# A change to a kernel

A Trainium2 kernel in raw Bass. Each change is traced through the code before it is run; then its result is given, and at the end why.

## The inputs

From the reference program:

~~~python
D_MODEL = 2048
BATCH = 1
SEQ = 256
DEPTH = 1
N_BRANCHES = 3
POOL_WINDOWS = (2, 4, 8, 16)
N_POOL_GROUPS = 4
POOL_DIM = D_MODEL // 2
POOL_GROUP_DIM = POOL_DIM // N_POOL_GROUPS
CONV_DIM = D_MODEL // 2
CONV_WIDTH = 3
N_HEADS = 8
HEAD_DIM = 128
N_KV_HEADS = 2
GROUP = N_HEADS // N_KV_HEADS
ATTN_DIM = N_HEADS * HEAD_DIM
IDX_HEADS = 16
IDX_DIM = 64
TOPK_MAX = 256
Q_BLOCK = 128
NUM_BUCKETS = 32
MAX_EXACT = NUM_BUCKETS // 2
MAX_DISTANCE = 128
BRANCH_DIM = D_MODEL // 2
MLP_HIDDEN = 4 * D_MODEL
NORM_EPS = 1e-6
IN_SPLITS = (POOL_DIM, CONV_DIM, CONV_DIM, CONV_DIM, ATTN_DIM, N_KV_HEADS * HEAD_DIM,
             N_KV_HEADS * HEAD_DIM, IDX_HEADS * IDX_DIM, IDX_DIM, IDX_HEADS)
IN_WIDTH = sum(IN_SPLITS)
CTX_LEN = 256
GRID_W = 64
ATT_W = (3 * D_MODEL) // 4
N_Q_HEADS = ATT_W // HEAD_DIM
N_KV_HEADS_2 = 4
Q_PER_KV = N_Q_HEADS // N_KV_HEADS_2
KV_W = N_KV_HEADS_2 * HEAD_DIM
FNET_W = D_MODEL // 4
N_FNET_GROUPS = 4
FNET_GROUP = FNET_W // N_FNET_GROUPS
def setup_inputs(seed=0):
    out = dict(first_inputs(seed))
    for name, value in second_inputs(seed + 1).items():
        if name != "x":
            out[name + "_2"] = value
    return out
def setup_inputs(seed=0):
    import zlib
    import numpy as np
    out = dict(_drawn_inputs(seed))
    spreads = {}
    factors = {'ctx_2': 5.758,
     'b_ada_2': 8.0,
     'norm_g_2': 8.0,
     'q_norm_g_2': 8.0,
     'k_norm_g_2': 8.0,
     'final_g_2': 5.563}
    for name, (base, spread) in spreads.items():
        noise = np.random.default_rng([zlib.crc32(name.encode()), seed]).standard_normal(out[name].shape)
        drawn = base * np.exp(spread * noise) if base else spread * noise
        out[name] = __import__('jax').numpy.asarray(drawn.astype(out[name].dtype))
    for name, factor in factors.items():
        out[name] = (out[name] * factor).astype(out[name].dtype)
    return out
~~~

## The kernel

This version passes the check below. Parts that the changes do not touch are left out, as marked.

~~~python
import math
from collections import defaultdict
from contextlib import ExitStack
import numpy as np
import concourse.bass as bass
from concourse import mybir
from concourse.alu_op_type import AluOpType as ALU
ACT = mybir.ActivationFunctionType
AX = mybir.AxisListType.X
F32 = mybir.dt.float32
F32R = mybir.dt.float32r
D = 2048
EPS = 1e-6
KC = 2
NRAW = 5
# ... lines 16 to 20 left out
def constants():
# ... lines 22 to 34 left out
    rs = np.tile(np.stack([-si, si], 2).reshape(256, 128), (1, 4))
    rc = rc.reshape(2, 128, 512).transpose(1, 0, 2).reshape(128, 1024)
    rs = rs.reshape(2, 128, 512).transpose(1, 0, 2).reshape(128, 1024)
# ... lines 38 to 41 left out
    cd = np.concatenate([np.cos(b), -np.sin(b)], 1) / math.sqrt(256 * 128)
    f = {"k_ident": np.eye(128), "k_recip": np.tile(1.0 / np.arange(1, 17), (128, 1)), "k_onehot": onehot, "k_cm": cm, "k_rc": rc, "k_rs": rs,
# ... lines 44 to 50 stand in the diff
        self.nkt, self.kt0, self.fresh = nkt, kt0, fresh
        self.w = w.rearrange("(k p) n -> p k n", p=128)[:, wk0:wk0 + nkt, :]
        self.n = sum(c[1] for c in cols)
class Steps:
    def __init__(self, sem):
        self.sem, self.n = sem, 0
    def up(self):
        self.n += 1
        return 1
def job_list(a):
    w_in, w_in2 = a["w_in"][0], a["w_in_2"][0]
# ... lines 62 to 69 stand in the diff
            Job("pool1", "W", "x0", w_in, blk(512), "pool", 1)]
    for b in range(2):
        jobs += [Job(f"cu{b}", "W", "x0", w_in, blk(1024 + 512 * b), "cu", b),
                 Job(f"cc{b}", "W", "x0", w_in, blk(2048 + 512 * b), "cc", b),
                 Job(f"cb{b}", "W", "x0", w_in, blk(3072 + 512 * b), "cb", b)]
    jobs += [Job("q0", "W", "x0", w_in, blk(4096), "copy"), Job("q1", "W", "x0", w_in, blk(4608), "copy")]
# ... lines 76 to 99 left out
    def pa(c):
# ... lines 101 to 104 left out
def program(nc, a, out, scratch_e, scratch_x):
    ctx = ExitStack()
    with ctx:
        ctx.enter_context(nc.allow_low_precision("float32 values are kept in two exact float32r parts"))
        jobs = job_list(a)
        chunks, of, given = [], {}, [0, 0]
        for i, j in enumerate(jobs):
            of[j.name] = j
            j.pair, j.first = i % 2, len(chunks)
            chunks += [(j, k) for k in range(0, j.nkt, KC)]
            j.end = len(chunks)
            j.before = given[j.pair]
            given[j.pair] += RELEASES[j.ep]
            j.after = given[j.pair]
        NQ = len(chunks)
# ... lines 120 to 126 stand in the diff
            ada_after[q].append(n)
            n += 1
        loads = []
        ada_at = {}
        for q in range(NQ):
# ... lines 132 to 135 left out
        pe_at, act_at, dve_at = defaultdict(list), defaultdict(list), defaultdict(list)
        def side(table, q, part, *arg):
            table[q].append((part, arg))
        side(pe_at, 5, "vectors_b")
        side(dve_at, 6, "vectors_b", 0)
        side(act_at, 6, "vectors_b")
        side(dve_at, 7, "vectors_b", 1)
        for u in range(2, 8):
            side(pe_at, u - 1, "turn_x", u)
# ... lines 145 to 150 stand in the diff
        for u in range(12):
            q = of["vw"].end + 1 + 4 * (u // 2)
            if u % 2 == 0:
                side(pe_at, q, "index_dots", u)
            side(act_at, q + 1, "index_relu", u)
            side(dve_at, q + 1 + 2 * (u % 2), "index_sum", u)
        for tt in range(2):
# ... lines 158 to 186 left out
        for tt in range(2):
            side(dve_at, of["wo3"].end + tt, "x1_add", tt)
        for tt in range(2):
# ... lines 190 to 203 left out
        for s, q0, n in ((1, of["wo0"].first + 9, 1), (2, of["kc"].first + 6, 2), (3, of["vc"].first + 7, 2)):
# ... lines 205 to 251 left out
        raw = [sb(f"raw{i}", [128, KC, 512]) for i in range(NRAW)]
# ... lines 253 to 263 left out
        whi, wlo = split_buffers("whi", 64), split_buffers("wlo", 192)
        op0_at = line(64)
        op0h, op0l = sb("op0h", [128, 16, 256], F32R), sb("op0l", [128, 16, 256], F32R)
        op1_at = line(64)
        op1h, op1l = sb("op1h", [128, 16, 256], F32R), sb("op1l", [128, 16, 256], F32R)
        tmp = [sb(f"tmp{i}", [128, 512]) for i in range(6)]
        ident = sb("ident", [128, 128])
        vat = sb("vat", [128, 112])
        vbt = sb("vbt", [128, 114])
        csil = sb("csil", [128, 32])
        abt = sb("abt", [128, 32, 2])
# ... lines 275 to 280 stand in the diff
        stat = sb("stat", [128, 420])
# ... lines 282 to 284 left out
        def bg(name, shape, kb, dt=F32):
            return at(name, shape, big + int(kb * 1024), dt)
        qb = bg("qb", [128, 8, 256], 0)
# ... lines 288 to 296 left out
        mk = bg("mk", [128, 2, 256], 26)
# ... lines 298 to 304 stand in the diff
        yah, yal = bg("yah", [128, 8, 256], 52, F32R), bg("yal", [128, 8, 256], 60, F32R)
        cm = bg("cm", [128, 2, 256], 68)
        oneh = bg("oneh", [128, 384], 70)
        vst = bg("vst", [128, 128], 71.5)
# ... lines 309 to 344 left out
        def col(name, n=2):
            if name not in columns:
                columns[name] = used[0]
                used[0] += n
                assert used[0] <= 420
            return stat[:, columns[name]:columns[name] + n]
        bank = [ctx.enter_context(nc.psum_tensor(f"ps{i}", [128, 512], F32)) for i in range(8)]
        def pair_of(job):
            return bank[2 * job.pair], bank[2 * job.pair + 1]
        def half(ps):
            return ps[:, :].rearrange("p (k t) -> p k t", k=2)
        def sem(name):
            return ctx.enter_context(nc.semaphore("s_" + name))
        s_raw = [sem(f"raw{i}") for i in range(NRAW)]
        s_hi, s_lo, s_pe = sem("chunk_high"), sem("chunk_low"), sem("chunk_done")
        s_pair = [sem("pair0_read"), sem("pair1_read")]
        s_ada, s_adam, s_adav, s_a5 = sem("ada_block"), [sem("gate_summed0"), sem("gate_summed1")], sem("gate_added"), sem("gate_bias")
        s_adaq, s_adaf = sem("ada_quarters"), sem("ada_folded")
# ... lines 363 to 374 stand in the diff
        s_idx, s_idxr, s_idxs, s_mk = sem("index_dots"), sem("index_relu"), sem("index_sum"), sem("mask")
        s_v1 = sem("v1")
        s_winr, s_pwm, s_psc, s_phi, s_plo = sem("pool_window"), sem("pool_weight"), sem("pool_scaled"), sem("pool_high"), sem("pool_operand")
        s_cy, s_chi, s_clo = sem("conv_taps"), sem("conv_high"), sem("conv_operand")
# ... lines 379 to 404 left out
        norm_no = {v: i + 1 for i, v in enumerate(norms)}
        QK = ("kc", "k", "qq0", "qq1", "qq2")
        SILU = ("za0", "za1", "zb", "za2")
        ROWS = ("x0", "ctx", "x1", "x2")
        def norm_col(name, tt):
            w = 4 if name in QK else 1
            c = col(f"n_{name}{tt}", 2 * w)
            return c[:, 0:w], c[:, w:2 * w]
# ... lines 413 to 427 stand in the diff
                                         ("c_2", 16, "l (r c) -> (l r) c"), ("c_ctx_2", 16, "(r c) -> r c")):
                        sp.dma_start(vsu[r0:r0 + n, :], a[name] if pat is None else a[name].rearrange(pat, c=128)).then_inc(s_vb, 16)
                        r0 += n
                    sp.dma_start(vsu[82:114, :], a["b_ada_2"][:, 0:4096].rearrange("l (r c) -> (l r) c", c=128)).then_inc(s_vb, 16)
                if i >= NRAW:
                    was, mm = loads[i - NRAW]
                    if was == "w":
                        sp.wait_ge(s_lo, mm + 1)
                    else:
                        sp.wait_ge(s_ada, mm + 1)
# ... lines 438 to 461 left out
        def _(pool):
            def rstd(name, tt):
                r = norm_no[name, tt]
                dst = norm_col(name, tt)[1]
                pool.wait_ge(s_var, r)
                pool.tensor_tensor(dst, dst, mhalf[:, 0:dst.shape[-1]], ALU.pow).then_inc(s_rstd, 1)
            def ada_sum(j):
                g = gbc[:, 512 * (j - 8):512 * (j - 7)]
                pool.wait_ge(s_ada, 8 * j + 8)
                pool.partition_all_reduce(tmp[4 + j % 2][:, :], tmp[4 + j % 2][:, :], 128, bass.bass_isa.ReduceOp.add).then_inc(s_adam[j % 2], 1)
                pool.wait_ge(s_a5, 32)
                pool.wait_ge(s_adam[j % 2], 1 + (j - 8) // 2)
# ... lines 474 to 481 stand in the diff
            pool.dma_start(gqk[:, 0, :], a["q_norm_g_2"].partition_broadcast(128).rearrange("p a n -> p (a n)")).then_inc(s_gqk, 16)
            pool.dma_start(gqk[:, 1, :], a["k_norm_g_2"].partition_broadcast(128).rearrange("p a n -> p (a n)")).then_inc(s_gqk, 16)
# ... lines 484 to 491 stand in the diff
                           bass.AP(scratch_e.tensor, 8 * SKEW, [[384, 8], [0, 128], [1, 384]])).then_inc(s_skew, 16)
# ... lines 493 to 496 left out
            pool.dma_start(g1b[:, :], a["norm_gains"][0, 1:2, :].partition_broadcast(128).rearrange("p a n -> p (a n)")).then_inc(s_g1b, 16)
            for i in range(4):
                t, c = i // 2, 1024 * (i % 2)
                pool.wait_ge(s_pe, of["g20"].first + 8 + 6 * i)
                pool.dma_start(X[:, t, c:c + 1024], a["x"][0, 128 * t:128 * t + 128, c:c + 1024]).then_inc(s_xr, 16)
            for i in range(4):
                t, c = i // 2, 1024 * (i % 2)
                pool.wait_ge(s_pe, of["g23"].end + 2 * i)
# ... lines 505 to 544 left out
            for i in range(4):
                t, c = i // 2, 1024 * (i % 2)
                pool.wait_ge(s_pe, of["pa0"].first + 4 * i)
# ... lines 548 to 550 left out
            pool.wait_ge(s_pe, of["pa3"].end)
            pool.dma_start(fgb[:, :], a["final_g_2"].partition_broadcast(128)).then_inc(s_fgb, 16)
            ada_sum(11)
            rstd("x3", 0)
            rstd("x3", 1)
# ... lines 556 to 567 stand in the diff
                    for tt in range(2):
                        mm = pe.transpose(bank[4 + kt % 4][:, 128 * tt:128 * tt + 128], x0[:, tt, 128 * kt:128 * kt + 128], ident[:, :])
                    mm.then_inc(s_turn0, 1)
            def turn_x(u):
                s, kp = u // 8, u % 8
                if s == 0:
                    turn_x0(u)
                    return
                src = (None, ctxs, macc, macc)[s]
                ps = bank[4 + u % 4]
                if kp == 0:
                    pe.wait_ge(s_rows, 2 * s)
                if kp >= 4:
                    pe.wait_ge(s_turned, u - 11)
                elif kp == 0 and s == 1:
                    pe.wait_ge(s_ya, 8)
                    pe.wait_ge(s_acol, 1)
                elif s == 2:
                    pe.wait_ge(s_turned, u - 11)
                elif kp == 0 and s == 3:
                    pe.wait_ge(s_qkr, 2)
                for i in range(4):
# ... lines 590 to 595 stand in the diff
            def bias_row():
                pe.wait_ge(s_oneh, 16)
                pe.wait_ge(s_relb, 16)
                pe.wait_ge(s_oper, 8)
                pe.matmul(bank[4][0:8, 0:384], a5[0:32, 0:8], oneh[0:32, :], start=True, stop=True).then_inc(s_erow, 1)
            def ada_fold():
                pe.wait_ge(s_adaq, 16)
                pe.matmul(bank[6][:, 0:256], foldm[:, :], quart[:, :, :, :], start=True, stop=True).then_inc(s_adaf, 1)
            def index_dots(u):
                tt, _, i = units[u]
                nh, nk = (2, 256) if tt else (4, 128)
                if u == 0:
                    pe.wait_ge(s_pair[of["qi0"].pair], of["qi0"].after)
                    pe.wait_ge(s_pair[of["qi1"].pair], of["qi1"].after)
# ... lines 610 to 620 left out
            def pool_weight(g):
# ... lines 622 to 723 left out
            def fourier_d(g):
                pe.wait_ge(s_ftr, g + 1)
                if g:
                    pe.wait_ge(s_fv, g)
                for i in range(2):
# ... lines 729 to 735 stand in the diff
                if job.x in ("x0", "ctx", "x1", "x2"):
                    pe.wait_ge(s_oper, 8 * ("x0", "ctx", "x1", "x2").index(job.x) + k // 2 + 1)
                elif job.x == "pool":
                    pe.wait_ge(s_plo, k // 2 + 1)
                elif job.x == "conv":
                    pe.wait_ge(s_clo, k // 2 + 1)
                elif job.x == "ya":
# ... lines 743 to 753 left out
            def chunk(q, tts=(0, 1), half=None):
                job, k = chunks[q]
                banks = pair_of(job)
                xh, xl = hi_of[job.x], lo_of[job.x]
                h, l = whi[job.mode][q % NSPL], wlo[job.mode][q % NSPL]
                if k == 0 and job.before:
                    pe.wait_ge(s_pair[job.pair], job.before)
                elif job.name == "qi1" and k == 0:
# ... lines 762 to 767 stand in the diff
                    if q == 0:
                        pe.wait_ge((s_lo0, s_lo)[kk], 1)
                        pe.wait_ge((s_oper0, s_oper)[kk], 1)
                    ka, first, last = job.kt0 + k + kk, k + kk == 0, k + kk == job.nkt - 1
# ... lines 772 to 789 left out
                if half == 0:
                    if q == NQ - 1:
                        mm.then_inc(s_o2half, 1)
                elif 1 in tts:
                    mm.then_inc(s_pe, 1)
                elif q == NQ - 1:
                    mm.then_inc(s_o2first, 1)
            def warm(n):
# ... lines 798 to 812 stand in the diff
                    parts[name](*arg)
                chunk(q)
            for q in range(NQ - NSPL, NQ):
                chunk(q, (0,))
            for half in range(2):
                for q in range(NQ - NSPL, NQ):
# ... lines 819 to 824 stand in the diff
                act.wait_ge(s_raw[i], v)
                if q >= NSPL:
                    act.wait_ge(s_pe, q - NSPL + 1)
                act.activation(whi[job.mode][q % NSPL][:, :, 0:job.n], raw[i][:, :, 0:job.n], ACT.Copy).then_inc(s_hi, 1)
            def square(src, junk, name, tt):
                act.activation(junk, src[:, tt, :], ACT.Square, accum_out=norm_col(name, tt)[0]).then_inc(s_sumsq, 1)
            def ctx_square(tt):
                act.wait_ge(s_ctxin[tt], 32)
                if tt:
                    act.wait_ge(s_sumsq, 3)
                square(ctxs, ctxj[:, :], "ctx", tt)
            def x1_square(tt):
                act.wait_ge(s_x1, tt + 1)
                square(X, macc[:, tt, :], "x1", tt)
# ... lines 839 to 848 stand in the diff
                    turn_x0(u)
                    return
                ps, tm = bank[4 + u % 4], tmp[2 + u % 2]
                act.wait_ge(s_turn, u - 7)
                if kp >= 2:
                    act.wait_ge(s_oper, u - 1)
                if u == 8:
                    act.wait_ge(s_acol, 1)
                elif u == 24:
                    act.wait_ge(s_dnsq, 8)
                for j in range(2):
                    kt = 2 * kp + j
                    scale = (None, acol[:, kt, 1:2], vat[:, 32 + kt:33 + kt], acol[:, kt, 0:1])[s]
                    bias = (0.0, abt[:, kt, 1:2], 0.0, abt[:, kt, 0:1])[s]
                    i = act.activation(tm[:, 256 * j:256 * j + 256], ps[:, 256 * j:256 * j + 256], ACT.Identity, bias=bias, scale=scale)
                i.then_inc(s_turned, 1)
            def vectors_b():
                act.wait_ge(s_vbt, 1)
                act.activation(csil[:, :], vbt[:, 50:82], ACT.Sigmoid).then_inc(s_csig, 1)
            def index_relu(u):
# ... lines 869 to 872 left out
            def pool_scale(g):
# ... lines 874 to 876 left out
                for dt in range(2):
                    c = 2 * g + dt
                    act.activation(tmp[5][:, 256 * dt:256 * dt + 256], bank[7][:, 256 * dt:256 * dt + 256], ACT.Copy,
                                   scale=vbt[:, c:c + 1]).then_inc(s_psc, 1)
# ... lines 881 to 894 left out
            def scale_qk(s, tt):
                job, rs = of[QK[s]], norm_col(QK[s], tt)[1]
# ... lines 897 to 912 left out
            def softmax2_exp(h):
                e = h % 2
                for tt in range(2):
# ... lines 916 to 919 left out
                    act.activation(tmp[2 * e + tt][:, :], bank[4 + 2 * e + tt][:, :], ACT.Exp, bias=st[:, 1:2], scale=ATT_SCALE,
                                   accum_out=st[:, 2:3]).then_inc(s_exp2, 1)
            def turn2(h):
                e = h % 2
                for tt in range(2):
                    act.wait_ge(s_tr2, 2 * h + tt + 1)
                    act.activation(tmp[2 * e + tt][:, :], bank[4 + 2 * e + tt][:, :], ACT.Copy).then_inc(s_trr2, 1)
            def values2(h):
                act.wait_ge(s_atv, h + 1)
                act.activation(op1h[:, h, :], tmp[4 + h % 2][:, 0:256], ACT.Copy).then_inc(s_ahi, 1)
            def fourier_t(g):
# ... lines 931 to 935 left out
                act.activation(tmp[4][:, :], bank[6][:, :], ACT.Copy).then_inc(s_ftr, 1)
# ... lines 937 to 948 stand in the diff
            def ep_kk(job, b0, b1):
                act.activation(kt1[:, :, :], half(b0), ACT.Copy).then_inc(s_pair[job.pair], 1)
                act.activation(kid[:, :], b1[:, 0:256], ACT.Copy).then_inc(s_pair[job.pair], 1)
            def ep_vw(job, b0, b1):
                for tt, b in ((0, b0), (1, b1)):
                    act.activation(v1[:, tt, :], b[:, 0:256], ACT.Copy).then_inc(s_v1, 1)
            def ep_pool(job, b0, b1):
                for i, b in ((0, b0), (1, b1)):
                    act.activation(pu[job.arg][:, 2 * i:2 * i + 2, 8:264], half(b), ACT.Copy).then_inc(s_pair[job.pair], 1)
            def ep_cu(job, b0, b1):
                if job.arg:
                    act.wait_ge(s_pair[of["cb0"].pair], of["cb0"].after)
                for i, b in ((0, b0), (1, b1)):
                    act.activation(cu[:, 2 * i:2 * i + 2, :], half(b), ACT.Copy).then_inc(s_pair[job.pair], 1)
# ... lines 963 to 1031 left out
            def ep_qk(job, b0, b1):
                s = QK.index(job.name)
                t1 = (tmp[4], tmp[5]) if s == 0 else (rot[0], rot[1])
                for tt, b in ((0, b0), (1, b1)):
                    ss = norm_col(job.name, tt)[0]
# ... lines 1037 to 1074 left out
            def ep_o2(job, b0, b1):
                c = job.arg
                for tt in range(2):
                    if c == 3 and tt == 1:
                        for i in range(2):
                            act.wait_ge(s_o2v, 8 + i)
                            act.activation(tmp[3][:, 256 * i:256 * i + 256], X2[:, 1, 1536 + 256 * i:1792 + 256 * i], ACT.Square,
                                           accum_out=col("x3_halves")[:, i:i + 1]).then_inc(s_o2sq, 1)
                        break
                    act.wait_ge(s_o2v, 2 * c + tt + 1)
                    act.activation(tmp[2 * (c % 2) + tt][:, :], X2[:, tt, 512 * c:512 * c + 512], ACT.Square,
                                   accum_out=ss_all[:, 2, tt, c:c + 1]).then_inc(s_o2sq, 1)
                if c == 3:
                    act.wait_ge(s_rstd, norm_no["x3", 1])
                    act.wait_ge(s_o2g, 6)
                    x = X2[:, 1, 0:768]
# ... lines 1091 to 1110 stand in the diff
                if q + AHEAD < NQ:
                    high(q + AHEAD)
                if q in ends and ends[q].ep in eps:
                    if q < NQ - 1:
                        act.wait_ge(s_pe, q + 1)
                    eps[ends[q].ep](ends[q], *pair_of(ends[q]))
        @block.vector
# ... lines 1118 to 1124 stand in the diff
                x, h = raw[landed["w", q][0]][:, :, 0:job.n], whi[job.mode][q % NSPL][:, :, 0:job.n]
                v.wait_ge(s_hi, q + 1)
                v.tensor_tensor(wlo[job.mode][q % NSPL][:, :, 0:job.n], x, h.bitcast(F32), ALU.subtract).then_inc(s_lo, 1)
# ... lines 1128 to 1157 left out
            def variance(name, tt, n):
                ss, rs = norm_col(name, tt)
# ... lines 1160 to 1167 left out
            def low_x0(u, j):
                k = 2 * u + j
                v.wait_ge(s_x0hi, k + 1)
                i = v.scalar_tensor_tensor(op0l[:, k, :], bank[4 + k % 4][:, 0:256], vat[:, k:k + 1], op0h[:, k, :].bitcast(F32), ALU.mult, ALU.subtract)
                if j:
                    i.then_inc(s_oper, 1)
                elif u == 0:
                    i.then_inc(s_oper0, 1)
            def turn_x(u):
                if u < 8:
                    low_x0(u, 0)
                    low_x0(u, 1)
                    return
                s, k = u // 8, 2 * (u % 8)
                h, l, x = (op0h, hch)[s == 1][:, k:k + 2, :], (op0l, hcl)[s == 1][:, k:k + 2, :], half(tmp[2 + u % 2])
                if u == 8:
                    v.wait_ge(s_pe, of["b23"].end)
                v.wait_ge(s_turned, u - 7)
# ... lines 1186 to 1191 stand in the diff
                    v.tensor_copy(vbt[:, :], bank[3][:, 128:242]).then_inc(s_vbt, 1)
                else:
# ... lines 1194 to 1196 left out
            def bias_row():
                v.wait_ge(s_erow, 1)
                v.tensor_copy(erow[0:8, :], bank[4][0:8, 0:384]).then_inc(s_erow_v, 1)
            def index_sum(u):
                tt, par, i = units[u]
                nh, nk = (2, 256) if tt else (4, 128)
                s, first = sc[:, tt, 0:nk], u in (0, 8)
# ... lines 1204 to 1222 left out
            def top_rounds(tt, r):
# ... lines 1224 to 1241 left out
            def pool_window(g):
# ... lines 1243 to 1263 left out
            def pool_low(g):
                v.wait_ge(s_phi, g + 1)
                v.tensor_tensor(op1l[:, 2 * g:2 * g + 2, :], half(tmp[5]), op1h[:, 2 * g:2 * g + 2, :].bitcast(F32), ALU.subtract).then_inc(s_plo, 1)
            def conv_taps(b, c):
# ... lines 1268 to 1383 left out
            def values2(h):
# ... lines 1385 to 1395 left out
                v.tensor_tensor(op1l[:, h, :], tm[:, 0:256], op1h[:, h, :].bitcast(F32), ALU.subtract).then_inc(s_att, 1)
            def fourier_d(g):
# ... lines 1398 to 1405 left out
                v.tensor_tensor(tmp[5][:, 0:128], bank[7][:, 0:128], tmp[5][:, 256:384], ALU.add).then_inc(own.sem, own.up())
                v.tensor_tensor(tmp[5][:, 128:256], bank[7][:, 0:128], tmp[5][:, 256:384], ALU.subtract).then_inc(own.sem, own.up())
                v.wait_ge(own.sem, own.n)
# ... lines 1409 to 1420 stand in the diff
            def ep_vw(job, b0, b1):
# ... lines 1422 to 1424 left out
            def ep_cc(job, b0, b1):
# ... lines 1426 to 1429 left out
                for i, b in ((0, b0), (1, b1)):
                    v.tensor_tensor(cz[:, 2 * i:2 * i + 2, 2:258], half(b), cu[:, 2 * i:2 * i + 2, :], ALU.mult).then_inc(s_pair[job.pair], 1)
# ... lines 1432 to 1566 left out
            def ep_o2_last(job, b0, b1):
                v.wait_ge(s_adav, 4)
                tm, x, y = tmp[2], X2[:, 0, 1536:2048], tmp[0]
                pre, rs = norm_col("x3", 0)
# ... lines 1571 to 1592 left out
                v.tensor_scalar(X2[:, 0, 0:1536], X2[:, 0, 0:1536], rs, None, ALU.mult).then_inc(s_fin, 1)
                ss = col("x3_halves")
                pre, rs = norm_col("x3", 1)
                v.wait_ge(s_o2sq, 8)
                v.tensor_scalar(pre, ss[:, 0:1], pre, None, ALU.add).then_inc(own.sem, own.up())
                v.wait_ge(own.sem, own.n)
                v.wait_ge(s_pe, job.end)
                columns(1)
                v.wait_ge(s_o2sq, 9)
                v.tensor_scalar(rs, ss[:, 1:2], pre, 1.0 / D, ALU.add, ALU.mult).then_inc(s_var, 1)
                v.wait_ge(s_rstd, norm_no["x3", 1])
                v.wait_ge(s_o2g, 9)
                v.tensor_scalar(X2[:, 1, 1536:2048], tmp[1][:, :], rs, None, ALU.mult).then_inc(s_fin, 1)
# ... lines 1606 to 1641 stand in the diff
                if q + AHEAD < NQ:
                    low(q + AHEAD)
                    for i in ada_after[q + AHEAD]:
                        ada(i)
                if q == NQ - 1:
                    ep_o2_last(ends[q], *pair_of(ends[q]))
                elif q in ends and ends[q].ep in eps:
                    v.wait_ge(s_pe, q + 1)
# ... lines 1650 to 1669 left out
~~~

## The check

Each version is built for the chip and then run in the instruction-level simulator with its race detector on. The run must end, and the outputs must be finite and agree with the reference within bounds. A version can fail by a data race, a semaphore race, a deadlock, NaN or inf, wrong values, a read of memory that it has not written, or a refusal by the build. The simulator fills memory that was never written with NaN and refuses most reads of bytes that still belong to an earlier tile.

## Change 1, to the kernel above

~~~diff
--- before.py
+++ after.py
@@ -44,7 +44,7 @@
          "k_cs": cs, "k_cd": cd}
     return {n: np.ascontiguousarray(v, dtype=np.float32) for n, v in f.items()}
 RELEASES = {"copy": 2, "kk": 2, "vw": 2, "pool": 2, "cu": 2, "cc": 2, "cb": 2, "gate": 4, "br": 2, "wo": 2, "up": 2, "dn": 2,
-            "qk": 2, "v": 2, "silu": 2, "gate2": 4, "pb": 2, "pa": 2, "o2": 2}
+            "qi": 2, "qk": 2, "v": 2, "silu": 2, "gate2": 4, "pb": 2, "pa": 2, "o2": 2}
 class Job:
     def __init__(self, name, mode, x, w, cols, ep, arg=None, nkt=16, kt0=0, wk0=0, fresh=False):
         self.name, self.mode, self.x, self.cols, self.ep, self.arg = name, mode, x, cols, ep, arg
@@ -62,8 +62,8 @@
     wbr, wg = a["w_branch"][0], a["w_gate"][0]
     def blk(c0):
         return [(c0, 512)]
-    jobs = [Job("qi0", "W", "x0", w_in, blk(5632), "copy", fresh=True),
-            Job("qi1", "W", "x0", w_in, blk(6144), "copy"),
+    jobs = [Job("qi0", "W", "x0", w_in, blk(5632), "qi", fresh=True),
+            Job("qi1", "W", "x0", w_in, blk(6144), "qi"),
             Job("kk", "W", "x0", w_in, [(5120, 256), (6656, 64), (6656, 64)], "kk"),
             Job("vw", "T", "x0", w_in, [(5376, 256), (6720, 16)], "vw"),
             Job("pool0", "W", "x0", w_in, blk(0), "pool", 0),
@@ -120,7 +120,7 @@
         ends = {j.end - 1: j for j in jobs}
         ada_after = defaultdict(list)
         n = 0
-        for q in (list(range(of["qi1"].first + 2, of["vw"].first, 3)) + list(range(of["pool0"].first, NQ, 3)))[:13] + list(range(of["q0"].first + 2, NQ, 3))[:51]:
+        for q in (list(range(of["qi1"].first + 5, of["vw"].first, 3)) + list(range(of["pool0"].first, NQ, 3)))[:13] + list(range(of["q0"].first + 2, NQ, 3))[:51]:
             ada_after[q].append(n)
             n += 1
         for q in list(range(of["ga1"].first + 3, NQ, 3))[:31] + [of["ga1"].first + 99]:
@@ -145,6 +145,17 @@
         for u in range(3, 8):
             side(act_at, u - 2, "turn_x", u)
             side(dve_at, u - 2, "turn_x", u)
+        for tt in range(2):
+            side(act_at, 4 + tt, "x0_square", tt)
+            side(dve_at, 4 + tt, "x0_var", tt)
+        side(dve_at, 7, "x0_diagonal")
+        side(pe_at, 8, "x0_spread")
+        side(dve_at, 9, "x0_spread")
+        side(dve_at, 9, "scale_qi", 0)
+        side(dve_at, 17, "scale_qi", 1)
+        for p in range(8):
+            side(act_at, of["qi1"].first + 2 + p, "x0_high", p)
+            side(dve_at, of["qi1"].first + 3 + p, "x0_low", p)
         side(pe_at, 7, "bias_row")
         side(dve_at, 8, "bias_row")
         units = [(1, par, i) for i in range(4) for par in range(2)] + [(0, par, i) for i in range(2) for par in range(2)]
@@ -275,6 +286,7 @@
         acol = sb("acol", [128, 16, 2])
         quad = sb("quad", [128, 4])
         a5 = tmp[5]
+        spread, diagonal, ones = tmp[4][:, 0:256], tmp[4][:, 256:512], tmp[5][:, 128:256]
         gqk = sb("gqk", [128, 2, 128])
         mhalf = sb("mhalf", [128, 4])
         recip = sb("recip", [128, 16])
@@ -298,7 +310,7 @@
         mx = bg("mx", [128, 16, 256], 28)
         cu = bg("cu", [128, 4, 256], 32)
         pw = bg("pw", [128, 4, 2, 256], 36)
-        junk0 = bg("junk0", [128, 2048], 36)
+        junk0 = bg("junk0", [128, 2048], 14)
         cz = bg("cz", [128, 4, 258], 44)
         gt = [bg(f"gt{i}", [128, 4, 256], 44 + 4 * i) for i in range(2)]
         x0 = bg("x0", [128, 2, 2048], 52)
@@ -363,12 +375,15 @@
         s_acol = sem("ada_columns")
         s_dve = sem("dve_step")
         s_const = sem("pool_constants")
-        s_x = [sem(f"x_rows{i}") for i in range(2)]
+        s_x = [sem(f"x_columns{i}") for i in range(4)]
         s_va, s_vb, s_ident = sem("vectors_a"), sem("vectors_b"), sem("ident")
         s_vst, s_vat, s_vsu, s_vbt, s_csig, s_csil = sem("va_turned"), sem("vat"), sem("vb_turned"), sem("vbt"), sem("c_sigmoid"), sem("c_silu")
         s_cm, s_gqk, s_oneh, s_relb, s_pm, s_pw = sem("cm"), sem("gqk"), sem("oneh"), sem("rel_bias"), sem("recip"), sem("pw")
         s_sumsq, s_var, s_rstd, s_rows = sem("row_squares"), sem("variance"), sem("rstd"), sem("rows_normed")
-        s_x0n, s_x0a, s_o2first = sem("x0_rows_normed"), sem("x0_rows_scaled"), sem("o2_first_rows")
+        s_o2first = sem("o2_first_rows")
+        s_ones, s_diag, s_spread, s_rb = sem("ones"), sem("x0_diagonal"), sem("x0_spread"), sem("x0_spread_read")
+        s_xsum, s_xn, s_xnhi, s_xnop = sem("x0_parts_summed"), sem("x0_normed"), sem("x0_normed_high"), sem("x0_operand")
+        s_hi0 = sem("chunk_high_first")
         s_zero, s_turn0, s_x0hi, s_oper0, s_lo0 = sem("zeros"), sem("x_turned_first"), sem("x0_high"), sem("x_operand_first"), sem("chunk_low_first")
         s_turn, s_turned, s_oper = sem("x_turned"), sem("x_scaled"), sem("x_operand")
         s_skew, s_erow, s_erow_v, s_erow_w, s_bt = sem("bias_copies"), sem("bias_row"), sem("bias_row_read"), sem("bias_row_stored"), sem("bias_table")
@@ -413,15 +428,15 @@
         block = ctx.enter_context(nc.Block())
         @block.sync
         def _(sp):
-            def rows_of(x, tt):
-                return a[x][0, 128 * tt:128 * tt + 128, :]
-            for t in range(2):
-                sp.dma_start(x0[:, t, :], rows_of("x", t)).then_inc(s_x[t], 16)
+            x_columns = a["x"][0].rearrange("(t p) c -> p t c", p=128)
+            def columns_of_x(j):
+                sp.dma_start(x0[:, :, 512 * j:512 * j + 512], x_columns[:, :, 512 * j:512 * j + 512]).then_inc(s_x[j], 16)
+            columns_of_x(0)
             sp.dma_start(ident[:, :], a["k_ident"]).then_inc(s_ident, 16)
-            sp.dma_start(vst[0:64, :], a["norm_gains"].rearrange("l g (r c) -> (l g r) c", c=128)).then_inc(s_va, 16)
-            sp.dma_start(vst[64:112, :], a["b_gate"].rearrange("l g (r c) -> (l g r) c", c=128)).then_inc(s_va, 16)
             for i, (kind, m) in enumerate(loads):
-                if i == 4:
+                if 2 <= i <= 4:
+                    columns_of_x(i - 1)
+                if i == 5:
                     r0 = 0
                     for name, n, pat in (("pool_scale", 8, "l (r c) -> (l r) c"), ("conv_w", 24, "l k (r c) -> (l k r) c"),
                                          ("norm_g_2", 16, "l (r c) -> (l r) c"), ("q_norm_g_2", 1, None), ("k_norm_g_2", 1, None),
@@ -474,8 +489,6 @@
                 pool.tensor_tensor(g, g, tmp[4 + j % 2][:, :], ALU.add).then_inc(s_adav, 1)
             pool.memset(mhalf[:, :], -0.5).then_inc(s_const, 1)
             pool.wait_ge(s_const, 1)
-            rstd("x0", 0)
-            rstd("x0", 1)
             pool.wait_ge(s_raw[0], 16)
             pool.dma_start(oneh[0:32, :], a["k_onehot"]).then_inc(s_oneh, 16)
             pool.dma_start(cm[:, :, :], a["k_cm"].rearrange("p (t s) -> p t s", t=2)).then_inc(s_cm, 16)
@@ -484,8 +497,19 @@
             pool.dma_start(recip[:, :], a["k_recip"]).then_inc(s_pm, 16)
             pool.dma_start(a5[0:32, 0:8], a["rel_bias"]).then_inc(s_relb, 16)
             pool.dma_start(pw[:, :, :, :], a["pool_w"].rearrange("l g (c p) d -> p (l g) c d", p=128)).then_inc(s_pw, 16)
+            rstd("x0", 0)
+            rstd("x0", 1)
             pool.wait_ge(s_erow_v, 1)
             pool.dma_start(bass.AP(scratch_e.tensor, 8 * SKEW, [[384, 8], [1, 384]]), erow[0:8, :]).then_inc(s_erow_w, 16)
+            pool.wait_ge(s_rb, 1)
+            for p in range(8):
+                x = half(tmp[2 + p % 2])
+                pool.wait_ge(s_pe, of["qi1"].first + p + 1)
+                if p >= 2:
+                    pool.wait_ge(s_xnop, p - 1)
+                pool.tensor_tensor(x, op0h[:, 2 * p:2 * p + 2, :].bitcast(F32), op0l[:, 2 * p:2 * p + 2, :].bitcast(F32), ALU.add).then_inc(s_xsum, 1)
+                pool.wait_ge(s_xsum, p + 1)
+                pool.tensor_tensor(x, x, spread.unsqueeze(1).broadcast_to([128, 2, 256]), ALU.mult).then_inc(s_xn, 1)
             pool.wait_ge(s_pe, of["pool1"].first)
             pool.wait_ge(s_erow_w, 16)
             pool.dma_start(bass.AP(scratch_e.tensor, 0, [[SKEW, 8], [513, 128], [1, 384]]),
@@ -556,12 +580,7 @@
         @block.tensor
         def _(pe):
             def turn_x0(u):
-                if u == 1:
-                    pe.wait_ge(s_vat, 1)
-                if u in (2, 3):
-                    pe.wait_ge(s_x0a, 1)
-                else:
-                    pe.wait_ge(s_x0n, (3, 4, 0, 0, 6, 6, 6, 6)[u])
+                pe.wait_ge(s_x[u // 2], 16)
                 if u >= 2:
                     pe.wait_ge(s_oper, u - 1)
                 for kt in (2 * u, 2 * u + 1):
@@ -590,6 +609,11 @@
                     kt, tt = 2 * kp + i // 2, i % 2
                     mm = pe.transpose(ps[:, 128 * i:128 * i + 128], src[:, tt, 128 * kt:128 * kt + 128], ident[:, :])
                 mm.then_inc(s_turn, 1)
+            def x0_spread():
+                pe.wait_ge(s_ones, 1)
+                pe.wait_ge(s_diag, 1)
+                pe.wait_ge(s_oper, 8)
+                pe.matmul(bank[6][:, 0:256], ones, diagonal, start=True, stop=True).then_inc(s_spread, 1)
             def vectors_b():
                 pe.wait_ge(s_vb, 128)
                 pe.transpose(bank[3][:, 128:242], vsu[0:114, :], ident[0:114, 0:114]).then_inc(s_vsu, 1)
@@ -729,7 +753,7 @@
                     x = tmp[4][:, :].rearrange("p (e c t) -> p e c t", e=2, c=2)[:, :, i, :]
                     mm = pe.matmul(bank[7][:, 0:256], cdt[:, i, :], x, start=i == 0, stop=i == 1)
                 mm.then_inc(s_fd, 1)
-            parts = {"turn_x": turn_x, "vectors_b": vectors_b, "bias_row": bias_row, "ada_fold": ada_fold, "index_dots": index_dots, "pool_weight": pool_weight,
+            parts = {"turn_x": turn_x, "x0_spread": x0_spread, "vectors_b": vectors_b, "bias_row": bias_row, "ada_fold": ada_fold, "index_dots": index_dots, "pool_weight": pool_weight,
                      "scores1": scores1, "turn1": turn1, "values1": values1, "turn_x": turn_x,
                      "turn_qk": turn_qk, "scores2": scores2, "turn2": turn2, "values2": values2, "fourier_t": fourier_t, "fourier_d": fourier_d}
             def operand_wait(job, k):
@@ -762,6 +786,8 @@
                     pe.wait_ge(s_vbt, 1)
                 if job.fresh and q:
                     operand_wait(job, k)
+                elif job.name == "kk":
+                    pe.wait_ge(s_xnop, k // 2 + 1)
                 if q:
                     pe.wait_ge(s_lo, q + 1)
                 for kk in range(KC):
@@ -798,15 +824,14 @@
                 for i in range(n):
                     pe.matmul(bank[3][:, 0:256], tmp[0][:, 0:128], tmp[0][:, 0:256], start=True, stop=True)
             pe.wait_ge(s_zero, 1)
-            warm(12)
+            warm(4)
             pe.wait_ge(s_ident, 16)
             pe.wait_ge(s_va, 32)
-            pe.transpose(bank[7][:, 0:112], vst[0:112, :], ident[0:112, 0:112]).then_inc(s_vst, 1)
-            warm(4)
+            pe.transpose(bank[2][:, 0:112], vst[0:112, :], ident[0:112, 0:112]).then_inc(s_vst, 1)
             turn_x(0)
-            warm(1)
+            warm(2)
             turn_x(1)
-            warm(1)
+            warm(2)
             assert not any(pe_at[q] for q in range(NQ - NSPL, NQ))
             for q in range(NQ - NSPL):
                 for name, arg in pe_at[q]:
@@ -819,6 +844,20 @@
                     chunk(q, (1,), half)
         @block.scalar
         def _(act):
+            act.dma_start(vst[0:64, :], a["norm_gains"].rearrange("l g (r c) -> (l g r) c", c=128)).then_inc(s_va, 16)
+            act.dma_start(vst[64:112, :], a["b_gate"].rearrange("l g (r c) -> (l g r) c", c=128)).then_inc(s_va, 16)
+            def high_first(kk):
+                act.wait_ge(s_raw[0], 16)
+                act.activation(whi["W"][0][:, kk, :], raw[0][:, kk, :], ACT.Copy).then_inc((s_hi0, s_hi)[kk], 1)
+            def x0_square(tt):
+                if tt:
+                    act.wait_ge(s_sumsq, 1)
+                for j in range(2):
+                    act.wait_ge(s_x[j], 16)
+                act.activation(junk0[:, 0:1024], x0[:, tt, 0:1024], ACT.Square, accum_out=col("x0_parts")[:, tt:tt + 1]).then_inc(s_sumsq, 1)
+            def x0_high(p):
+                act.wait_ge(s_xn, p + 1)
+                act.activation(op0h[:, 2 * p:2 * p + 2, :], half(tmp[2 + p % 2]), ACT.Copy).then_inc(s_xnhi, 1)
             def high(q):
                 job, k = chunks[q]
                 i, v = landed["w", q]
@@ -839,10 +878,14 @@
             def x2_square(tt):
                 act.wait_ge(s_x2, tt + 1)
                 square(X, macc[:, tt, :], "x2", tt)
+            def turn_x0_part(kt):
+                if kt == 0:
+                    act.wait_ge(s_vat, 1)
+                act.wait_ge(s_turn0, kt + 1)
+                act.activation(op0h[:, kt, :], bank[4 + kt % 4][:, 0:256], ACT.Identity, scale=vat[:, kt:kt + 1]).then_inc(s_x0hi, 1)
             def turn_x0(u):
-                for kt in (2 * u, 2 * u + 1):
-                    act.wait_ge(s_turn0, kt + 1)
-                    act.activation(op0h[:, kt, :], bank[4 + kt % 4][:, 0:256], ACT.Identity, scale=vat[:, kt:kt + 1]).then_inc(s_x0hi, 1)
+                turn_x0_part(2 * u)
+                turn_x0_part(2 * u + 1)
             def turn_x(u):
                 s, kp = u // 8, u % 8
                 if s == 0:
@@ -937,12 +980,12 @@
             def fourier_d(g):
                 act.wait_ge(s_fv, g + 1)
                 act.activation(op1h[:, 12 + g, :], tmp[5][:, 0:256], ACT.Copy).then_inc(s_fhi, 1)
-            parts = {"vectors_b": vectors_b, "ctx_square": ctx_square, "x1_square": x1_square, "x2_square": x2_square, "turn_x": turn_x, "index_relu": index_relu,
+            parts = {"x0_square": x0_square, "x0_high": x0_high, "vectors_b": vectors_b, "ctx_square": ctx_square, "x1_square": x1_square, "x2_square": x2_square, "turn_x": turn_x, "index_relu": index_relu,
                      "pool_scale": pool_scale, "softmax1_exp": softmax1_exp,
                      "turn1": turn1, "values1": values1, "scale_qk": scale_qk, "turn_qk": turn_qk, "softmax2_exp": softmax2_exp, "turn2": turn2,
                      "values2": values2, "fourier_t": fourier_t, "fourier_d": fourier_d, "split_kc": split_kc}
             def ep_copy(job, b0, b1):
-                c = {"qi0": 0, "qi1": 4, "q0": 0, "q1": 4}[job.name]
+                c = {"q0": 0, "q1": 4}[job.name]
                 if job.name == "q0":
                     act.wait_ge(s_idx, 12)
                 act.activation(qb[:, c:c + 2, :], half(b0), ACT.Copy).then_inc(s_pair[job.pair], 1)
@@ -1091,20 +1134,14 @@
                     act.activation(x, x, ACT.Copy, scale=norm_col("x3", 1)[1]).then_inc(s_fina, 1)
             eps = {"copy": ep_copy, "kk": ep_kk, "vw": ep_vw, "pool": ep_pool, "cu": ep_cu, "cb": ep_cb, "gate": ep_gate, "br": ep_br,
                    "wo": ep_wo, "up": ep_up, "dn": ep_dn, "qk": ep_qk, "v": ep_v, "silu": ep_silu, "gate2": ep_gate2, "pa": ep_pa, "o2": ep_o2}
-            for t in range(2):
-                act.wait_ge(s_x[t], 16)
-                if t:
-                    act.wait_ge(s_sumsq, 1)
-                act.activation(junk0[:, 0:1024], x0[:, t, 0:1024], ACT.Square, accum_out=col("x0_parts")[:, t:t + 1]).then_inc(s_sumsq, 1)
-            for i in range(3):
-                high(i)
-                if i == 0:
-                    act.wait_ge(s_vat, 1)
-                turn_x(i)
-                if i == 1:
-                    act.wait_ge(s_rstd, 2)
-                    x = x0[:, 1, 512:1024]
-                    act.activation(x, x, ACT.Copy, scale=norm_col("x0", 1)[1]).then_inc(s_x0a, 1)
+            turn_x0_part(0)
+            high_first(0)
+            turn_x0_part(1)
+            high_first(1)
+            turn_x(1)
+            high(1)
+            turn_x(2)
+            high(2)
             for q in range(NQ):
                 for name, arg in act_at[q]:
                     parts[name](*arg)
@@ -1118,7 +1155,7 @@
         def _(v):
             own = Steps(s_dve)
             def low_first(kk):
-                v.wait_ge(s_hi, 1)
+                v.wait_ge((s_hi0, s_hi)[kk], 1)
                 v.tensor_tensor(wlo["W"][0][:, kk, :], raw[0][:, kk, :], whi["W"][0][:, kk, :].bitcast(F32), ALU.subtract).then_inc((s_lo0, s_lo)[kk], 1)
             def low(q):
                 job = chunks[q][0]
@@ -1186,6 +1223,32 @@
                 v.tensor_copy(h, x).then_inc(own.sem, own.up())
                 v.wait_ge(own.sem, own.n)
                 v.tensor_tensor(l, x, h.bitcast(F32), ALU.subtract).then_inc(s_oper, 1)
+            def x0_var(tt):
+                part, (ss, rs), x = col("x0_parts")[:, tt:tt + 1], norm_col("x0", tt), x0[:, tt, 1024:2048]
+                for j in (2, 3):
+                    v.wait_ge(s_x[j], 16)
+                v.tensor_tensor_reduce(junk0[:, 1024:2048], x, x, 1.0, D * EPS, ALU.mult, ALU.add, ss).then_inc(own.sem, own.up())
+                v.wait_ge(own.sem, own.n)
+                v.wait_ge(s_sumsq, tt + 1)
+                v.tensor_scalar(rs, part, ss, 1.0 / D, ALU.add, ALU.mult).then_inc(s_var, 1)
+            def x0_diagonal():
+                v.wait_ge(s_rstd, 2)
+                for tt in range(2):
+                    op = v.tensor_scalar(diagonal[:, 128 * tt:128 * tt + 128], ident[:, :], norm_col("x0", tt)[1], None, ALU.mult)
+                op.then_inc(s_diag, 1)
+            def x0_spread():
+                v.wait_ge(s_spread, 1)
+                v.tensor_copy(spread, bank[6][:, 0:256]).then_inc(s_rb, 1)
+                v.wait_ge(s_rb, 1)
+            def scale_qi(n):
+                job = of[f"qi{n}"]
+                v.wait_ge(s_pe, job.end)
+                for i, b in enumerate(pair_of(job)):
+                    c = 4 * n + 2 * i
+                    v.tensor_tensor(qb[:, c:c + 2, :], half(b), spread.unsqueeze(1).broadcast_to([128, 2, 256]), ALU.mult).then_inc(s_pair[job.pair], 1)
+            def x0_low(p):
+                v.wait_ge(s_xnhi, p + 1)
+                v.tensor_tensor(op0l[:, 2 * p:2 * p + 2, :], half(tmp[2 + p % 2]), op0h[:, 2 * p:2 * p + 2, :].bitcast(F32), ALU.subtract).then_inc(s_xnop, 1)
             def vectors_b(step):
                 if step == 0:
                     v.wait_ge(s_vsu, 1)
@@ -1409,12 +1472,12 @@
                 v.tensor_tensor(tmp[5][:, 0:256], tmp[5][:, 0:256], zs[:, 12 + g, :], ALU.mult).then_inc(s_fv, 1)
                 v.wait_ge(s_fhi, g + 1)
                 v.tensor_tensor(op1l[:, 12 + g, :], tmp[5][:, 0:256], op1h[:, 12 + g, :].bitcast(F32), ALU.subtract).then_inc(s_four, 1)
-            parts = {"vectors_b": vectors_b, "bias_row": bias_row, "index_sum": index_sum, "top_rounds": top_rounds, "pool_window": pool_window, "pool_low": pool_low, "conv_taps": conv_taps,
+            parts = {"x0_var": x0_var, "x0_diagonal": x0_diagonal, "x0_spread": x0_spread, "scale_qi": scale_qi, "x0_low": x0_low, "vectors_b": vectors_b, "bias_row": bias_row, "index_sum": index_sum, "top_rounds": top_rounds, "pool_window": pool_window, "pool_low": pool_low, "conv_taps": conv_taps,
                      "softmax1_max": softmax1_max, "softmax1_scale": softmax1_scale, "values1": values1, "fold_map": fold_map, "ada_quarters": ada_quarters,
                      "ada_columns": ada_columns, "row_var": row_var, "row_norm": row_norm, "turn_x": turn_x, "x1_add": x1_add, "mlp_add": mlp_add,
                      "turn_qk": turn_qk, "split_kc": split_kc, "rotate": rotate, "softmax2_max": softmax2_max, "softmax2_scale": softmax2_scale, "values2": values2, "fourier_d": fourier_d}
             def ep_copy(job, b0, b1):
-                c = {"qi0": 2, "qi1": 6, "q0": 2, "q1": 6}[job.name]
+                c = {"q0": 2, "q1": 6}[job.name]
                 if job.name == "q0":
                     v.wait_ge(s_idx, 12)
                 v.tensor_copy(qb[:, c:c + 2, :], half(b1)).then_inc(s_pair[job.pair], 1)
@@ -1606,36 +1669,18 @@
                 v.tensor_scalar(X2[:, 1, 768:1536], X2[:, 1, 768:1536], rs, None, ALU.mult).then_inc(s_fin, 1)
             eps = {"copy": ep_copy, "vw": ep_vw, "cc": ep_cc, "cb": ep_cb, "br": ep_br, "wo": ep_wo, "up": ep_up, "dn": ep_dn, "qk": ep_qk,
                    "silu": ep_silu, "pb": ep_pb, "pa": ep_pa, "o2": ep_o2}
-            def x0_var(tt):
-                part, (ss, rs), x = col("x0_parts")[:, tt:tt + 1], norm_col("x0", tt), x0[:, tt, 1024:2048]
-                v.wait_ge(s_x[tt], 16)
-                v.tensor_tensor_reduce(junk0[:, 1024:2048], x, x, 1.0, D * EPS, ALU.mult, ALU.add, ss).then_inc(own.sem, own.up())
-                v.wait_ge(own.sem, own.n)
-                v.wait_ge(s_sumsq, tt + 1)
-                v.tensor_scalar(rs, part, ss, 1.0 / D, ALU.add, ALU.mult).then_inc(s_var, 1)
-            def x0_norm(tt, c0, c1):
-                x = x0[:, tt, c0:c1]
-                v.wait_ge(s_rstd, tt + 1)
-                v.tensor_scalar(x, x, norm_col("x0", tt)[1], None, ALU.mult).then_inc(s_x0n, 1)
             v.memset(tmp[0][:, 0:256], 0.0).then_inc(s_zero, 1)
-            x0_var(0)
-            x0_norm(0, 0, 512)
-            x0_var(1)
-            x0_norm(0, 512, 1024)
+            v.memset(ones, 1.0).then_inc(s_ones, 1)
             v.wait_ge(s_vst, 1)
-            v.tensor_copy(vat[:, :], bank[7][:, 0:112]).then_inc(s_vat, 1)
-            x0_norm(1, 0, 256)
+            v.tensor_copy(vat[:, :], bank[2][:, 0:112]).then_inc(s_vat, 1)
+            low_x0(0, 0)
             low_first(0)
-            x0_norm(1, 256, 512)
-            low_x0(0, 0)
+            low_x0(0, 1)
             low_first(1)
-            low_x0(0, 1)
+            turn_x(1)
             low(1)
-            turn_x(1)
+            turn_x(2)
             low(2)
-            turn_x(2)
-            x0_norm(0, 1024, 2048)
-            x0_norm(1, 1024, 2048)
             for q in range(NQ):
                 for name, arg in dve_at[q]:
                     parts[name](*arg)
~~~

### Trace

1. Hunks in order.
- RELEASES gains "qi": 2; qi0 and qi1 take ep "qi".
- The first ada position moves from `qi1.first + 2` to `+ 5`.
- New sides: x0_square, x0_var, x0_diagonal, x0_spread, scale_qi, x0_high, x0_low.
- spread and diagonal are halves of tmp[4]; ones is tmp[5][:,128:256]; junk0 moves from 36 to 14 KiB.
- Semaphores: four s_x, plus s_ones, s_diag, s_spread, s_rb, s_xsum, s_xn, s_xnhi, s_xnop, s_hi0; s_x0n and s_x0a go.
- Sync loads x by 512 columns; the vst loads go to ScalarE's queue; the vb loads move to i == 5.
- GpSimd issues its early loads before rstd, then renormalises op0 in tmp[2], tmp[3].
- PE transposes raw x0, puts vst in bank[2], multiplies ones by diagonal into bank[6], and waits on s_xnop in kk.
- ScalarE and VectorE get new preambles; ep_copy loses qi0 and qi1.

2. Job positions. Each of qi0, qi1, kk, vw has 16 k-tiles in steps of 2, so 8 chunks: qi0 is 0..7, qi1 8..15, kk 16..23, vw 24..31, pool0 from 32. Ada positions 13, 16, 19, 22 give four instead of five; `[:13]` still fills from pool0, so 13 + 51 = 64 stays.

3. Column loads. `s_x[j]` covers columns 512j..512j+511, that is kt 4j..4j+3, and `pe.wait_ge(s_x[u // 2], 16)` for u = 0, 1 names j = 0, for u = 7 names j = 3. x0_square reads 0:1024 after j 0 and 1; x0_var reads 1024:2048 after 2 and 3. Each semaphore has one DMA, so 16 means landed. Both vst loads share s_va, but the wait is for the full 32.

4. Preamble. Does any engine wait on work behind its own queue? PE turns kt 0..3 into banks 4..7 without an operand wait. ScalarE part 0 follows s_vat and s_turn0 1. VectorE `low_x0(0, 0)` raises s_oper0, `low_x0(0, 1)` raises s_oper to 1. `high_first` raises s_hi0 then s_hi to 1; `low_first` raises s_lo0 then s_lo to 1. Chunk 0 needs these four. PE turn_x(2) stands before chunk 1, after chunk 0, with s_oper 1. VectorE has already finished everything chunk 0 needs before its own turn_x(2). high(1) makes s_hi 2, low(1) makes s_lo 2. No cycle.

5. Raw slot 0 is reloaded at i = 5 after s_lo 1. That is low_first(1), after low_first(0) on the same FIFO engine, and each followed its ScalarE read. The vb loads come before that wait; eight DMAs give the 128 awaited.

6. PSUM in the start-up. vst goes to bank[2], read by VectorE into vat. Warm matmuls use bank[3] and turns use 4..7, so no shared bank. qi1 first touches banks 2 and 3 after s_vbt; VectorE's vat read precedes its vbt copy. Turn u ≥ 2 waits for s_oper u - 1, which follows both readers of the reused banks. For kt 4 in bank 4, s_oper 1 closes the reads of kt 0.

7. Statistics. x0_square(0), (1) raise s_sumsq to 1 and 2; x0_var follows, giving s_var 1, 2. rstd takes norm numbers 1, 2. The GpSimd items ahead of rstd are the memset of mhalf, the s_const and s_raw[0] waits and DMA issues, none dependent on s_diag. The erow wait now follows rstd, so VectorE can pass x0_diagonal at q 7 and reach bias_row at q 8.

8. Can pw race with junk0? pw is 36..44 KiB and is now loaded before the squares; junk0, 8 KiB, is 14..22, so they are disjoint. qb is 0..8 and mk starts at 26. The placements in lines 288 to 296 are left out; the printed lines show no overlap.

9. Spread. PE at q 8 waits for s_ones, s_diag, s_oper 8. ones is [128,128] and diagonal [128,256], so every output row is rstd of token n. The last readers of bank 6's kt 14 precede s_oper 8. ident reaches VectorE through PE's s_ident wait and s_vst. rel_bias writes tmp[5] columns 0..7 and ones holds 128..255. VectorE copies the bank to tmp[4] and waits for s_rb before using it. bias_row's bank 4 is separate.

10. qi epilogues. Raw q times rstd by token equals q of normalised x, since gains are already in op0. scale_qi(0) at q 9 waits for s_pe 8, writes qb slots 0..3 and raises s_pair[0] twice; scale_qi(1) waits for 16, writes 4..7 and raises s_pair[1] twice. These meet RELEASES 2 and kk's and vw's `before`. One PSUM and one SBUF input is legal for VectorE.

11. Renormalisation. p = 0: GpSimd waits for s_pe 9, so chunk 8, the last reader of k-tiles 0 and 1, is done. It adds high and low into tmp[2], waits for s_xsum 1, multiplies by spread, s_xn 1. ScalarE overwrites op0h at q 10, VectorE op0l at q 11. p = 4 needs s_pe 13 and s_xnop 3, so tmp[2]'s use by p = 2 has ended. p = 7 needs s_pe 16 and s_xnop 6. All operands are SBUF, legal for GpSimd, and `s_xsum` orders the same-engine read after write.

12. Does kk see partial data? Chunk 16 waits for s_xnop 1, chunk 20 for 5, chunk 23 for 8; later jobs follow on PE. Low p sits at VectorE q 11 + p, so p = 7 at 18. At q 17 scale_qi(1) waits for chunk 15, whose weights were prepared earlier, and chunk 15 has no s_xnop wait. Chunk 16's weights and x0_low(0) precede that wait too. The loop closes forwards.

13. Another user of tmp[2..4] in q 9..18? Printed sides there are only the new ones. The ada body is left out; printed ada_sum uses tmp[4 + j % 2] only with j ≥ 8, far later. A use for small j cannot be shown.

14. Numbers. The high and low sum restores the scaled value nearly to fp32 before one multiply and a new split, so rounding changes slightly. Index selection could be sensitive, but no printed line turns this into an error.

15. Weighing. The riskiest new access is the in-place rewrite of op0h and op0l while PE still runs x0 jobs; `pool.wait_ge(s_pe, of["qi1"].first + p + 1)` and kk's `pe.wait_ge(s_xnop, k // 2 + 1)` close it. The residue is the unseen tenant of 14..22 KiB and the unseen ada scratch. The forecast is a pass.

Verdict before the run: it passes the check (chance of passing: 80 in 100).

### Result

The version passed the check. It also gave the right result on a Trainium2 chip.

## Why change 1 passed

A near version failed with a data race:

~~~text
RaceCondition: Single-core race (core 0)
WRITE(junk0_108) without proper synchronization with prior op WRITE(pw_107) that updates s_pw to 16, but this WRITE only waited on s_pw >= 0. The prior op is SDMA packets on SWDGE queue 0 (qPoolDynamic) engines 0,1,2,3,4,5,6,7,8,9,10,11,12,13,14,15 (#6 on engine 0).
Prior Instruction I-1943 :  PL DMACopy out=[dt.float32@pw_107_set:[[2048, 128], [256, 8], [1, 256]]] in=[dt.float32@in_pool_w_set:[[256, 128], [32768, 8], [1, 256]]] queue=qPoolDynamic mode=Copy oob_is_err=True cce_op=AluOpType.bypass single_packet=False ant_dge_precooked=False  update:S[s_pw]+=16
[cut]
~~~

From that version to this one:

~~~diff
--- before.py
+++ after.py
@@ -311,5 +311,5 @@
         cu = bg("cu", [128, 4, 256], 32)
         pw = bg("pw", [128, 4, 2, 256], 36)
-        junk0 = bg("junk0", [128, 2048], 36)
+        junk0 = bg("junk0", [128, 2048], 14)
         cz = bg("cz", [128, 4, 258], 44)
         gt = [bg(f"gt{i}", [128, 4, 256], 44 + 4 * i) for i in range(2)]
~~~

The easiest place to break was the scratch of the x0 squares. `pw` is [4, 2, 256] float32 per partition, 8192 bytes at 36 to 44 KiB, and `junk0` is also 8192 bytes.

Before the change, `rstd("x0", 0)` and `rstd("x0", 1)` stood ahead of the `pw` DMA on the GpSimd queue. They waited for `s_var` 2, which follows both squares and both reductions, so `junk0` could share 36 KiB.

The change issues the `pw` DMA after only `s_const` and `s_raw[0]`, moves both `rstd` calls behind it, and puts the squares at q 4 and 5. Neither `x0_square` nor `x0_var` waits on `s_pw`. `junk0 = bg("junk0", [128, 2048], 14)` puts the scratch at 14 to 22 KiB, clear of `pw`.

With 36 kept, the message names exactly this pair: a write of `junk0_108` that "only waited on s_pw >= 0" against the write of `pw_107` that takes `s_pw` to 16.

The deciding rule is in the message: a write to bytes that an earlier DMA writes needs proper synchronization with that DMA, whose completion here is `s_pw` at 16. The Trainium skill's DMA page agrees that data has landed only at the full increment. The code gives the overlap. The tenants of 14 to 22 KiB are left out; the clean run shows no conflict there.

The trace in hindsight. The forecast was right. Step 8 decided it, by asking whether `pw` can race with `junk0` and finding 36..44 and 14..22 disjoint.

Step 8 is false in "pw is now loaded before the squares": the DMA is issued with no wait between it and the squares, so neither order holds, and only the addresses keep them apart. The step also left out that the old `rstd` calls had given the order.

Step 8 on 14..22 KiB and step 13 on the ada body rested on left-out lines. Step 12's "prepared earlier" rested on `AHEAD`, whose value is not printed. The pass settles these for the simulator, and step 14's rounding doubt too; the chip result was also right.

To carry over. When DMA issues move ahead of a wait on their queue, check which buffers share the destination's bytes and whether that wait was what ordered their use; if it was, make the addresses disjoint or order the two uses again, for example by letting the new user wait for the DMA's full increment.
